# A change to a kernel

A Trainium2 kernel in raw Bass. Each change is traced through the code before it is run; then its result is given, and at the end why.

## The inputs

From the reference program:

~~~python
D_MODEL = 1024
BATCH = 1
SEQ = 1024
DEPTH = 1
DEC_BATCH = 8
DEC_SEQ = 4
PAST_LEN = 2048
PAGE_SIZE = 128
M_HEADS = 4
M_HEAD_DIM = D_MODEL // 8
D_A = M_HEADS * M_HEAD_DIM
CONV_W = 4
M_CHUNK = 128
N_HEADS = 8
HEAD_DIM = D_MODEL // 16
D_B = N_HEADS * HEAD_DIM
KV_GROUPS = 2
HEADS_PER_GROUP = N_HEADS // KV_GROUPS
KV_W = KV_GROUPS * HEAD_DIM
CMP_STRIDE = 16
CMP_BLOCK = 2 * CMP_STRIDE
SLC_BLOCK = 64
N_SELECT = 16
WINDOW = 512
Q_BLOCK = 128
D_FF = -(-8 * D_MODEL // (3 * 256)) * 256
RMS_EPS = 1e-6
NEG = -1e30
BIG = 1e30
SIZES = (2 * D_A, D_A, D_A, M_HEADS, M_HEADS, D_B, KV_W, KV_W, KV_W, KV_W, KV_W, KV_W, 3 * N_HEADS, 2 * D_MODEL)
SPLITS = tuple(int(s) for s in np.cumsum(SIZES)[:-1])
D_IN = sum(SIZES)
kernel_name = "hybrid_mlstm_nsa_decoder_step"
~~~

The reference program's inputs, by name, type and shape:

~~~text
x_prompt: float32 [1, 1024, 1024]
x_sample: float32 [8, 4, 1024]
cache_k_cmp: float32 [1, 160, 128, 2, 64]
cache_v_cmp: float32 [1, 160, 128, 2, 64]
cache_k_slc: float32 [1, 160, 128, 2, 64]
cache_v_slc: float32 [1, 160, 128, 2, 64]
state_k_win: float32 [1, 8, 512, 2, 64]
state_v_win: float32 [1, 8, 512, 2, 64]
state_conv: float32 [1, 8, 3, 1024]
state_C: float32 [1, 8, 4, 128, 128]
state_n: float32 [1, 8, 4, 128]
state_m: float32 [1, 8, 4]
page_table: int32 [8, 16]
norm_mix: float32 [1, 1024]
w_in: float32 [1, 1024, 5408]
b_in: float32 [1, 5408]
conv_w: float32 [1, 4, 1024]
conv_b: float32 [1, 1024]
cmp_pos_k: float32 [1, 32, 64]
cmp_pos_v: float32 [1, 32, 64]
cmp_proj_k: float32 [1, 64, 64]
cmp_proj_v: float32 [1, 64, 64]
m_norm: float32 [1, 512]
w_a: float32 [1, 512, 1024]
w_b: float32 [1, 512, 1024]
w_o: float32 [1, 1024, 1024]
norm_ffn: float32 [1, 1024]
w_ffn_in: float32 [1, 1024, 5632]
w_ffn_out: float32 [1, 2816, 1024]
norm_final: float32 [1024]
~~~

## The kernel

This version passes the check below. Parts that the changes do not touch are left out, as marked.

~~~python
import math
from contextlib import ExitStack
import numpy as np
import concourse.bass as bass
from concourse import mybir
F32 = mybir.dt.float32
I32 = mybir.dt.int32
F32R = mybir.dt.float32r
U32 = mybir.dt.uint32
ALU = mybir.AluOpType
ACT = mybir.ActivationFunctionType
AX = mybir.AxisListType
P = 128
DM = 1024
KD = DM // P
SEQ = 1024
NB, NT = 8, 4
NS_TOK = NB * NT
TOK = SEQ + NS_TOK
QT = SEQ // P
TT = QT + 1
PAST, PAGE = 2048, 128
MH, MD = 4, 128
DA = MH * MD
CW = 4
NH, HD, NG = 8, 64, 2
HG = NH // NG
GD = NG * HD
STRIDE, CBLK = 16, 32
NSUB = PAST // STRIDE
SBLK, NSEL = 64, 16
NBLK = PAST // SBLK + 1
WIN = 512
DFF = 2816
FT = DFF // P
# ... lines 36 to 43 left out
C_AQ, C_KV, C_G, C_MRG = 2056, 2568, 3336, 3360
# ... lines 45 to 47 left out
FFN_RAW = 3
XT = CH // 4
TOKEN_CHUNKS = [(0, 512), (512, 512), (1024, NS_TOK)]
class Chain:
    def __init__(self, eng, sem, start=0):
        self.eng, self.sem, self.n = eng, sem, start
# ... lines 54 to 76 left out
class Compress:
    def __init__(self, k, off, top, spare):
# ... lines 79 to 87 left out
        off = spare
# ... lines 89 to 95 left out
        self.s_x = [k.sem(f"cmp_strides_loaded{i}") for i in range(2)]
# ... lines 97 to 115 left out
    def gather(self, pool, u):
        k = self.k
        if u >= 2:
            pool.wait_ge(self.s_prod, 2 * (u - 1))
        cache = (k.cache_k_cmp, k.cache_v_cmp)[u % 2]
        pool.indirect_dma_start(
            out=self.x[u % 2][:], out_offset=None,
            in_=cache[0].rearrange("q (s j) g d -> (q s) (j g d)", j=STRIDE),
            in_offset=bass.IndirectOffsetOnAxis(ap=k.page_idx[:, u // 2:u // 2 + 1], axis=0))\
            .then_inc(self.s_x[u % 2], 16)
    def load_prompt(self, pool, s_rows, n_rows):
# ... lines 127 to 134 left out
        for kv, src in enumerate((k.o_k_cmp, k.o_v_cmp)):
            pool.dma_start(self.x[u % 2][kv * half_p:(kv + 1) * half_p, :],
                           src[0][0, 0].rearrange("(n j) g d -> n (j g d)", j=STRIDE)).then_inc(self.s_x[u % 2], 16)
    def products(self, dve, u):
        prompt = u == self.NU - 1
        dve.wait_ge(self.s_x[u % 2], 16 * (u // 2 + 1) + 16 * prompt)
# ... lines 141 to 199 left out
class ChunkGates:
# ... lines 201 to 299 left out
    def arguments(self, dve):
# ... lines 301 to 305 left out
        last = self.run[:, P - 1:P]
# ... lines 307 to 311 left out
        dve.tensor_tensor(self.drop[:], self.start[:], last, ALU.subtract).then_inc(self.s_args, 1)
# ... lines 313 to 382 left out
def stage_project(k):
    nc, ps = k.nc, k.ps
    KB, NRAW, NSPLIT, LEAD = 4, 2, 3, 2
# ... lines 386 to 390 left out
    NBK = NJ * PER
# ... lines 392 to 397 left out
    off = k.RING_OFF
    hT_h, hT_l = k.at("fm_hT_h", off, [P, KD, TOK], F32R), k.hT_l
    off += KD * TOK * 4
    raw = [k.at(f"fm_raw{i}", off + i * KB * 512, [P, KB, P]) for i in range(NRAW)]
    off += NRAW * KB * 512
    w_h = [k.at(f"fm_w_h{i}", off + 2 * i * KB * 512, [P, KB, P], F32R) for i in range(NSPLIT)]
    w_l = [k.at(f"fm_w_l{i}", off + (2 * i + 1) * KB * 512, [P, KB, P], F32R) for i in range(NSPLIT)]
# ... lines 405 to 410 left out
    off = k.AT_OFF + 2 * TOK * 4
# ... lines 412 to 426 left out
    s_x = [k.sem(f"x_loaded{i}") for i in range(3)]
# ... lines 428 to 431 left out
    s_raw = [k.sem(f"fm_raw_full{i}") for i in range(NRAW)]
    s_wh, s_wl, s_used = k.sem("fm_w_h"), k.sem("fm_w_l"), k.sem("fm_block_used")
# ... lines 434 to 442 left out
    def w_cols(j, kt):
        w_in = k.w_in[0].rearrange("(k p) n -> p k n", p=P)[:, kt:kt + KB]
        kind, i = feats[j]
# ... lines 446 to 463 left out
        kind, i = feats[j]
        if kind in ("ks", "kw"):
# ... lines 466 to 469 left out
    with nc.Block() as block:
        @block.sync
        def _(sp):
            xp = k.x_prompt[0].rearrange("(t p) d -> p t d", p=P)
            for n, (a, b) in enumerate(lots):
                sp.dma_start(x_all[:, a:b, :], xp[:, a:b, :]).then_inc(s_x[n], 16)
            sp.dma_start(x_all[0:NS_TOK, QT, :], k.x_sample.rearrange("b t d -> (b t) d")).then_inc(s_x[2], 16)
            def load(n):
                if n >= NRAW:
                    sp.wait_ge(s_wl, n - NRAW + 1)
                for cols, src in w_cols(n // PER, n % PER * KB):
                    sp.dma_start(raw[n % NRAW][:, :, cols], src).then_inc(s_raw[n % NRAW], 16)
# ... lines 482 to 505 left out
            for n in range(NRAW, NBK):
# ... lines 507 to 510 left out
                if NBK - 24 <= n < NBK - 8 and n % 2 == 0:
                    part, kd = (n - NBK + 24) // 8, (n - NBK + 24) % 8
                    sp.wait_ge((s_xh, s_xl)[part], KD)
# ... lines 514 to 522 left out
                if n == JO * PER + 4:
                    sp.wait_ge(s_tail_evac, 8)
                    sp.dma_start(k.o_conv[0][0, 0], tail[0:CW - 1, :]).then_inc(s_tail_out, 16)
                    for b in range(NB):
                        first = CW - 1 + NT * b + 1
                        sp.dma_start(k.o_conv[1][0, b], tail[first:first + CW - 1, :]).then_inc(s_tail_out, 16)
# ... lines 529 to 537 left out
        def _(pool):
# ... lines 539 to 551 left out
            def split(n):
                pool.wait_ge(s_wh, n + 1)
                pool.tensor_tensor(w_l[n % NSPLIT][:], raw[n % NRAW][:], w_h[n % NSPLIT][:].bitcast(F32), ALU.subtract)\
                    .then_inc(s_wl, 1)
# ... lines 556 to 567 left out
        def _(act):
# ... lines 569 to 581 left out
            ):
                act.dma_start(rows[first:first + n, :], src).then_inc(s_rows, 16)
# ... lines 584 to 589 left out
            for tt in range(TT):
                if tt in (0, 2, 5):
                    n = (0, 2, 5).index(tt)
                    act.wait_ge(s_x[n], 32 if n == 2 else 16)
# ... lines 594 to 600 left out
            def split(n):
                if n >= NBK:
                    return
                act.wait_ge(s_raw[n % NRAW], full_at[n])
                if n >= NSPLIT:
                    act.wait_ge(s_used, n - NSPLIT + 1)
                act.copy(w_h[n % NSPLIT][:], raw[n % NRAW][:]).then_inc(s_wh, 1)
# ... lines 608 to 701 left out
        def _(dve):
# ... lines 703 to 713 left out
            dve.tensor_scalar(k.rstd_x[:], k.ss_x[:], 1.0 / DM, EPS, ALU.mult, ALU.add).then_inc(s_rstd, 1)
# ... lines 715 to 725 left out
            dve.scalar_tensor_tensor(k.page_idx[:], page_rows[:], 8.0, scratch[:], ALU.mult, ALU.add).then_inc(s_idx, 1)
# ... lines 727 to 783 left out
        def _(pe):
# ... lines 785 to 821 left out
            for n in range(NBK):
# ... lines 823 to 828 left out
                pe.wait_ge(s_wl, n + 1)
# ... lines 830 to 858 left out
    nc, ps = k.nc, k.ps
    V1 = MD + 1
    off = k.SPARE_OFF
# ... lines 862 to 873 left out
    off = k.WORK_OFF
# ... lines 875 to 917 left out
    S = QT
# ... lines 919 to 1269 left out
class SampleTables:
    def __init__(self, k):
        self.half, self.wa = NB // 2, WIN // P
        self.rows = NH * NT
        off = k.KT_OFF
# ... lines 1275 to 1278 left out
        self.same = k.at("same_token", off, [P, P])
# ... lines 1280 to 1284 left out
        self.before = k.at("block_before", off, [P, NBLK, NBLK])
        off += NBLK * NBLK * 4
        assert off <= k.CMP_OFF
        off = k.ROWS_OFF
        self.rel = k.at("slc_distance", off, [P, PAST])
        off += PAST * 4
# ... lines 1291 to 1298 left out
        self.head_hot, self.a_iota, self.win_mask = col("row_head", NH), col("a_iota", self.wa), col("win_mask", self.wa)
# ... lines 1300 to 1305 stand in the diff
        pool.iota(self.ids[:], pattern=[[0, 1]], base=0, channel_multiplier=1).then_inc(self.s_iota, 1)
# ... lines 1307 to 1311 left out
        pool.iota(self.rel_c[:], pattern=[[STRIDE, P]], base=CBLK - 1 - PAST, channel_multiplier=0, **io)
        pool.iota(self.rel[:], pattern=[[1, STRIDE], [STRIDE, NSUB]], base=-PAST, channel_multiplier=0, **io)
# ... lines 1314 to 1357 left out
def stage_nsa_prompt(k):
    nc, ps = k.nc, k.ps
    NCB = SEQ // STRIDE - 1
    LW = k.LW
    WT = LW // P
    SLEN = SEQ + LW + HD
    NS, NPT, NTB, LAG = 2 * HG, 4, 3, 2
    off = k.CMP_END
# ... lines 1366 to 1374 left out
    part = k.at("out_part", off, [P, HG * P])
    off += HG * P * 4
    assert off <= k.TOP
    off = k.ATTN_OFF
# ... lines 1379 to 1384 left out
    assert k.SPARE_OFF + 8192 <= k.HT_OFF
# ... lines 1386 to 1391 left out
    assert off <= k.ROWS_OFF
    batches = [(0, qt) for qt in range(QT)] + [(1, qt) for qt in reversed(range(QT))]
    NBAT = len(batches)
# ... lines 1395 to 1399 left out
    def key_tiles(qt):
        first = max(0, qt - WT + 1)
        return ([(SLC, kt, kt * P, P) for kt in range(qt + 1)]
                + [(WINB, kt, SEQ + (kt - first) * P, P) for kt in range(first, qt + 1)]
                + [(CMP, 0, SEQ + LW, NCB)])
    tiles = [(b, n, t) for b, (_, qt) in enumerate(batches) for n, t in enumerate(key_tiles(qt))]
    first_tile = [min(x for x, t in enumerate(tiles) if t[0] == b) for b in range(NBAT)] + [len(tiles)]
    def steps_at(b, n):
        count = first_tile[b + 1] - first_tile[b]
# ... lines 1409 to 1414 stand in the diff
    s_slc, s_win, s_cmp = k.sem("slc_scaled"), k.sem("win_scaled"), k.sem("cmp_scaled")
# ... lines 1416 to 1418 left out
    s_qh, s_q, s_last = k.sem("queries_h"), k.sem("queries"), k.sem("new_keys_kept")
# ... lines 1420 to 1427 left out
    with nc.Block() as block:
        @block.gpsimd
        def _(pool):
# ... lines 1431 to 1445 left out
            for b, (g, qt) in enumerate(batches):
                own, other = own_rows(g), other_rows(g)
# ... lines 1448 to 1453 stand in the diff
                pool.tensor_copy(q_hh[b % 2][other], src).then_inc(s_qh, 1)
                pool.wait_ge(s_qh, 2 * (b + 1))
                pool.tensor_tensor(q_l0[b % 2][own], src, q_hh[b % 2][own].bitcast(F32), ALU.subtract).then_inc(s_q, 1)
                pool.wait_ge(s_q, b + 1)
                if b:
                    scale_win_cmp(b - 1)
                if b == NBAT - 1:
                    k.sample.build(pool)
                if b == 0:
                    pool.tensor_copy(k.kT_last[:], k.kT[:, :, SEQ:TOK]).then_inc(s_last, 1)
                    pool.wait_ge(s_last, 1)
            scale_win_cmp(NBAT - 1)
        @block.tensor
        def _(pe):
# ... lines 1468 to 1481 left out
            def scores_win_cmp(u):
# ... lines 1483 to 1486 left out
                first, keys = max(0, qt - WT + 1) * P, (qt + 1) * P
                for a in range(0, keys - first, 512):
                    m = min(512, keys - first - a)
                    ks = k.keys_hl[g][1][:, first + a:first + a + m]
# ... lines 1491 to 1536 left out
        def _(act):
# ... lines 1538 to 1552 left out
            def high_part(x):
                b, n, (_, _, _, m) = tiles[x]
                act.wait_ge(s_turn, x + 1)
                if x >= NPT:
                    act.wait_ge(s_pv, x - NPT + 1)
                act.copy(pt_h[x % NPT][0:m, :], ps[0:m, 4 + x % NTB, :]).then_inc(s_ph, 1)
            def out_part(b):
                g, _ = batches[b]
                act.wait_ge(s_pv, first_tile[b + 1])
                if b:
                    act.wait_ge(s_out, b)
                act.copy(part[own_rows(g), :], ps[other_rows(g), 7, :]).then_inc(s_part, 1)
# ... lines 1565 to 1579 left out
        def _(dve):
            link = Chain(dve, s_chain)
            def room(u):
                b = u // HG
                if b >= 2:
                    dve.wait_ge(s_turn, first_tile[b - 1])
# ... lines 1586 to 1635 left out
            def out_sum(b):
# ... lines 1637 to 1639 left out
                dve.tensor_tensor(k.bT[own, :, qt * P:(qt + 1) * P], ps[own, 7, :].rearrange("p (i q) -> p i q", i=HG),
                                  part[own, :].rearrange("p (i q) -> p i q", i=HG), ALU.add).then_inc(s_out, 1)
# ... lines 1642 to 1650 left out
            for x, (b, n, _) in enumerate(tiles):
# ... lines 1652 to 1654 left out
                    if s == 5:
                        factors(u - 1)
# ... lines 1657 to 1663 stand in the diff
def stage_nsa_samples(k):
    nc, ps = k.nc, k.ps
    HALF = NB // 2
    R = NH * NT
    ROW = STRIDE * GD
    NC = NSUB - 1
    SLC, SNEW, WINC, WNEW, CMP = 0, PAST, PAST + NS_TOK, PAST + NS_TOK + WIN, PAST + 2 * NS_TOK + WIN
    WA = WIN // P
    t = k.sample
    q_pad, new_bias, same, token_of, rel_c, before, rel = (t.q_pad, t.new_bias, t.same, t.token_of, t.rel_c, t.before,
# ... lines 1674 to 1682 stand in the diff
    off = k.QK_OFF
# ... lines 1684 to 1691 stand in the diff
    off += WIN * 4
    xw = [k.at(f"window_rows{i}", off + i * 2048, [P, WA, GD]) for i in range(2)]
    off += 4096
    NTILE = STRIDE + WA + 3
# ... lines 1696 to 1699 left out
    off += WIN * 4
    row_gates = k.at("row_gates", off, [P, 2, 3])
# ... lines 1702 to 1708 stand in the diff
        t = k.at(name, off, [P, n], dtype)
        off += (n * 4 + 31) // 32 * 32
# ... lines 1711 to 1714 left out
    part, imp, rank = col("block_part", NBLK), col("importance", NBLK), col("block_rank", NBLK)
    drop, o_rows = col("block_drop", NBLK), col("out_rows", GD)
    assert off <= k.TOP
    gt = k.at("block_gt", pt_off, [P, NBLK, NBLK])
    eq = k.at("block_eq", pt_off + (NBLK * NBLK * 4 + 31) // 32 * 32, [P, NBLK, NBLK])
# ... lines 1720 to 1728 stand in the diff
    s_tables = k.sem("s_tables_ready")
    s_neg, s_exp, s_pb, s_ranked = k.sem("s_neg_ready"), k.sem("s_exps"), k.sem("s_blocks_ready"), k.sem("s_ranked")
# ... lines 1731 to 1734 left out
    KLOTS = (STRIDE + WA) // 4
    ptiles = ([(SLC + j * P, P) for j in range(STRIDE)] + [(WINC + a * P, P) for a in range(WA)]
# ... lines 1737 to 1743 left out
    for h in range(2):
        points.append(("cmp", h, 0, 0))
        for b in range(HALF):
            points += [("imp", h, b, 0)] * (b == 2) + [("key", h, b, n) for n in range(KLOTS)] + [("score", h, b, 0)]
# ... lines 1748 to 1750 left out
    def units_at(kind, h, b, n):
        if h == 0 and b == 0 and kind in ("cmp", "key", "score"):
# ... lines 1753 to 1757 left out
    for i, point in enumerate(points):
        last = all(units_at(*q) == 0 for q in points[i + 1:])
        unit0.append(UNITS if last else min(UNITS, unit0[-1] + units_at(*point)))
    def blocks_done(i):
        return range(unit0[i] // KB, unit0[i + 1] // KB)
    with nc.Block() as block:
        @block.sync
        def _(sp):
            w_in = k.w_in[0].rearrange("(k p) n -> p k n", p=P)
# ... lines 1767 to 1776 left out
            def gate_weights(m):
                if m >= NBLOCK:
                    return
                if m >= NW:
                    sp.wait_ge(s_wl, m - NW + 1)
                c, kt = C_MRG + m // 2 * P, m % 2 * KB
                sp.dma_start(w_raw[m % NW][:], w_in[:, kt:kt + KB, c:c + P]).then_inc(s_wraw[m % NW], 16)
            windows(0)
            windows(1)
            gate_weights(0)
# ... lines 1787 to 1794 stand in the diff
                if kind in ("score", "value"):
                    windows(2 * HALF * h + HALF * (kind == "value") + b + 2)
                for m in blocks_done(i):
                    gate_weights(m + 2 * NW)
            sp.wait_ge(s_wused, NBLOCK)
            for kd in range(0, KD, 2):
# ... lines 1801 to 1806 stand in the diff
        @block.gpsimd
        def _(pool):
            def gather(n):
                h, kv, b = loads[n]
                if n >= NX:
                    pool.wait_ge(s_slc_used, n - NX + 1)
                cache = (k.cache_k_slc, k.cache_v_slc)[kv]
                pool.indirect_dma_start(
                    out=x[n % NX][:].rearrange("p j x -> p (j x)"), out_offset=None,
                    in_=cache[0].rearrange("q (s j) g d -> (q s) (j g d)", j=STRIDE),
                    in_offset=bass.IndirectOffsetOnAxis(ap=k.page_idx[:, HALF * h + b:HALF * h + b + 1], axis=0))\
                    .then_inc(s_x[n % NX], 16)
            def remainder(m):
                if m >= NBLOCK:
                    return
# ... lines 1822 to 1835 stand in the diff
                        gather(used + NX)
                for m in blocks_done(i):
                    remainder(m + NW)
        @block.tensor
        def _(pe):
            lot = [0]
            def turn(tiles):
# ... lines 1843 to 1845 left out
                for c, (src, rows, m) in enumerate(tiles):
# ... lines 1847 to 1849 left out
            def evacuated(x_):
# ... lines 1851 to 1867 stand in the diff
                if h:
# ... lines 1869 to 1876 left out
            def block_sums(h):
                evacuated(lot[0] - 1)
                pe.wait_ge(s_pb, h + 1)
                pe.matmul(ps[:, 6, 0:NBLK], same[:], part[:], start=True, stop=True).then_inc(s_turn, 1)
                lot[0] += 1
            def keys(h, b, n):
                load = 2 * HALF * h + b
                if n < KLOTS - 1:
                    if n == 0:
                        pe.wait_ge(s_x[load % NX], 16 * (load // NX + 1))
                    turn([(x[load % NX][:, 4 * n + c, :], P, P) for c in range(4)])
# ... lines 1888 to 1890 left out
            def scores(h, b):
                bb, rows, x0 = HALF * h + b, slice(R * b, R * (b + 1)), lot[0] - KLOTS
                for c in range(PAST // 512):
# ... lines 1894 to 1909 left out
            def values(h, b):
# ... lines 1911 to 1913 left out
                pe.wait_ge(s_x[n % NX], 16 * (n // NX + 1))
# ... lines 1915 to 1945 left out
        def evacuate(eng, copy, which, h, n):
# ... lines 1947 to 1968 left out
            if a + 4 <= STRIDE + WA:
                copy(pt[:, a:a + 4, :].rearrange("p c q -> p (c q)"), src).then_inc(s_ev[which], 1)
                return
            for c, (_, m) in enumerate(ptiles[a:a + 4]):
# ... lines 1973 to 1975 left out
        def _(act):
            def high_part(m):
                if m >= NBLOCK:
                    return
                act.wait_ge(s_wraw[m % NW], 16 * (m // NW + 1))
                if m >= NW:
                    act.wait_ge(s_wused, m - NW + 1)
                act.copy(w_h[m % NW][:], w_raw[m % NW][:]).then_inc(s_wh, 1)
            def gate(f):
# ... lines 1985 to 1997 stand in the diff
                                   accum_out=sums[:, 2:3]).then_inc(s_exp, 1)
                elif kind == "key":
# ... lines 2000 to 2002 left out
                elif kind == "soft" and n:
                    act.wait_ge(s_neg, 2 * h + 2)
# ... lines 2005 to 2010 left out
                for m in blocks_done(i):
                    if m % 2:
                        gate(m // 2)
                    high_part(m + NW)
        @block.vector
        def _(dve):
# ... lines 2017 to 2019 left out
            for h in range(2):
# ... lines 2021 to 2024 left out
                dve.tensor_scalar(neg_tops[:, 2:3], tops[:, 2:3], -1.0, None, ALU.mult).then_inc(s_neg, 1)
# ... lines 2026 to 2063 left out
                dropped = drop[:, 0:NBLK - 1].unsqueeze(1).unsqueeze(3).to_broadcast(
                    [P, STRIDE, NBLK - 1, SBLK // STRIDE])
                dve.tensor_tensor(by_block, by_block, dropped, ALU.add)
                first = score[:, WINC:WNEW].rearrange("p (a n) -> p a n", a=WA)[:, :, 0]
                link(dve.tensor_tensor(first, first, win_mask[:], ALU.add))
                dve.tensor_reduce(tops[:, 0:1], score[:, SLC:SNEW + NS_TOK], AX.X, ALU.max)
                link(dve.tensor_reduce(tops[:, 1:2], score[:, WINC:WNEW + NS_TOK], AX.X, ALU.max))
                dve.tensor_scalar(neg_tops[:, 0:2], tops[:, 0:2], -1.0, None, ALU.mult).then_inc(s_neg, 1)
# ... lines 2072 to 2080 left out
                dve.tensor_copy(o_rows[:], ps[:, 4, 0:GD]).then_inc(s_o, 1)
# ... lines 2082 to 2089 left out
def stage_merge(k):
    nc, ps = k.nc, k.ps
# ... lines 2092 to 2098 stand in the diff
    a_l, a_h = k.at("aT_l", k.AT_OFF, [P, MH, TOK], F32R), k.at("aT_h", k.VA_OFF + act_bytes, [P, MH, TOK], F32R)
    assert k.VA_OFF + 2 * act_bytes <= k.AT_OFF
    off = k.QK_OFF
    GT = 512
    GH = (TOK - GT) // 2
# ... lines 2104 to 2108 left out
    w_h = [k.at(f"merge_w_h{i}", off + 2 * i * KB * 512, [P, KB, P], F32R) for i in range(NSPLIT)]
    w_l = [k.at(f"merge_w_l{i}", off + (2 * i + 1) * KB * 512, [P, KB, P], F32R) for i in range(NSPLIT)]
    off += 2 * NSPLIT * KB * 512
    assert off <= k.TOP
    off = k.SPARE2_OFF
    sig = [k.at(f"merge_sigmoid{i}", off + i * TOK * 4, [P, TOK]) for i in range(2)]
    tmp = k.at("merge_product", off + 2 * TOK * 4, [P, NCH, CH])
    assert off + 3 * TOK * 4 <= k.HB_OFF
    k.ffn_raw = [k.at(f"ffn_raw{i}", k.ROWS_OFF + i * KD * 512, [P, KD, P]) for i in range(FFN_RAW)]
    k.s_ffn_raw = [k.sem(f"ffn_raw_full{i}") for i in range(FFN_RAW)]
    off = k.ROWS_OFF + FFN_RAW * KD * 512
    x_rows = k.at("x_rows", off, [P, TT, DM])
    off += TT * DM * 4
    ss = k.at("x1_square_sums", off, [P, TOK])
    square = [k.at(f"x1_square{i}", off + (1 + i) * TOK * 4, [P, TOK]) for i in range(2)]
    assert off + 3 * TOK * 4 <= k.QK_OFF
# ... lines 2125 to 2131 left out
    NBK = len(blocks)
    ends = [src in "ab" or kt0 == KB for src, kt0, _ in blocks]
    product = [sum(ends[:n]) for n in range(NBK)]
    n_dma, full_at = [0] * NRAW, []
# ... lines 2136 to 2145 stand in the diff
    s_sq, s_ss, s_tot, s_rs = k.sem("x1_squared"), k.sem("x1_summed"), k.sem("x1_totals"), k.sem("x1_roots")
    s_ms = k.sem("x1_mean_squares")
# ... lines 2148 to 2156 left out
    with nc.Block() as block:
        @block.sync
        def _(sp):
            w_in = k.w_in[0].rearrange("(k p) n -> p k n", p=P)
# ... lines 2161 to 2166 stand in the diff
                cols = slice(f * P, (f + 1) * P)
                if src == "b":
                    for g in range(NG):
                        sp.dma_start(slot[g * HD:(g + 1) * HD], w_b[g, :, :, cols]).then_inc(full, 16)
                elif src == "a":
                    sp.dma_start(slot[:], w_a[:, :, cols]).then_inc(full, 16)
                elif src == "o":
                    sp.dma_start(slot[:], w_o[:, kt:kt + KB, cols]).then_inc(full, 16)
                else:
                    c = C_MRG + (src == "gate_b") * DM + f * P
                    sp.dma_start(slot[:], w_in[:, kt:kt + KB, c:c + P]).then_inc(full, 16)
# ... lines 2178 to 2183 left out
        def _(pool):
            for f in range(KD):
                pool.wait_ge(s_mul, 2 * (f + 1))
# ... lines 2187 to 2189 left out
            for i in range(XG):
                cols = slice(i * DM // XG, (i + 1) * DM // XG)
                pool.dma_start(x_rows[:, 0:QT, cols], xp[:, :, cols]).then_inc(s_x[i], 16)
                pool.dma_start(x_rows[0:NS_TOK, QT, cols], k.x_sample.rearrange("b t d -> (b t) d")[:, cols])\
                    .then_inc(s_x[i], 16)
# ... lines 2195 to 2200 left out
        def _(act):
            def split(n):
                if n >= NBK:
                    return
                act.wait_ge(s_raw[n % NRAW], full_at[n])
# ... lines 2206 to 2211 stand in the diff
                act.copy(a_h[:, kd, :], k.aT[:, kd, :]).then_inc(s_xh, 1)
            for n, (src, _, f) in enumerate(blocks[:NM]):
# ... lines 2214 to 2216 left out
                        act.copy(b_h[:, kd, :], k.bT[:, kd, :]).then_inc(s_xh, 1)
                if src.startswith("gate") and ends[n]:
# ... lines 2219 to 2229 stand in the diff
                act.copy(y_h[:, kd, :], y[:, kd, :]).then_inc(s_xh, 1)
            def square_tile(f):
# ... lines 2232 to 2235 left out
            for f in range(KD):
                for j, (a, m) in enumerate(TOKEN_CHUNKS):
# ... lines 2238 to 2248 left out
        def _(dve):
            def split(n):
# ... lines 2251 to 2253 left out
                dve.tensor_tensor(w_l[n % NSPLIT][:], raw[n % NRAW][:], w_h[n % NSPLIT][:].bitcast(F32), ALU.subtract)\
# ... lines 2255 to 2262 left out
            for n, (src, _, f) in enumerate(blocks[:NM]):
                split(n + LEAD)
                if n == 0:
                    for kd in range(HG):
                        split_operand(k.bT, b_h, b_l, kd, MH + kd)
# ... lines 2268 to 2274 stand in the diff
                    else:
                        if f:
                            dve.wait_ge(s_y, f)
                        dst = tmp[:]
                    dve.tensor_tensor(dst, sig[part][:].rearrange("p (c n) -> p c n", c=NCH), banks(product[n]), ALU.mult)\
                       .then_inc(s_mul, 1)
# ... lines 2281 to 2290 left out
            for c in range(NCH):
                dve.wait_ge(s_tot, c + 1)
                dve.tensor_scalar(k.rs[:, chunk(c)], ps[:, c, 0:CH], 1.0 / DM, EPS, ALU.mult, ALU.add).then_inc(s_ms, 1)
# ... lines 2294 to 2297 left out
        def _(pe):
# ... lines 2299 to 2302 left out
            for n, (src, kt0, f) in enumerate(blocks):
                p = product[n]
                if kt0 == 0:
                    if src.startswith("gate") and p:
                        pe.wait_ge(s_sig, 2 * f + int(src == "gate_b"))
                    elif src in "ab" and p > 1:
                        pe.wait_ge(s_mul, 2 * f + int(src == "b"))
                    elif src == "o" and f < 2:
                        pe.wait_ge(s_sig, 2 * KD)
                        pe.wait_ge(s_mul, 2 * KD)
# ... lines 2313 to 2323 left out
                if src == "o" and kt0 == 0:
                    if f % (KD // XG) == 0:
                        pe.wait_ge(s_x[f // (KD // XG)], 32)
# ... lines 2327 to 2338 left out
def stage_ffn(k):
    nc, ps = k.nc, k.ps
    HT = TOK // 2
    HC = HT // 2
    KB = KD
    NRAW, NSPLIT, LEAD = FFN_RAW, 3, 2
    raw, s_raw = k.ffn_raw, k.s_ffn_raw
    off = k.ROWS_OFF + NRAW * KB * 512
# ... lines 2347 to 2350 left out
    w_h = [k.at(f"ffn_w_h{i}", off + 2 * i * KB * 512, [P, KB, P], F32R) for i in range(NSPLIT)]
    w_l = [k.at(f"ffn_w_l{i}", off + (2 * i + 1) * KB * 512, [P, KB, P], F32R) for i in range(NSPLIT)]
    off += 2 * NSPLIT * KB * 512
    assert off <= k.TOP
    off = k.SPARE2_OFF + TOK * 4
# ... lines 2356 to 2368 left out
    NBK = len(blocks)
# ... lines 2370 to 2372 left out
    s_silu, s_mul, s_ah, s_al, s_x2 = (k.sem("silu_done"), k.sem("act_multiplied"), k.sem("act_h_ready"),
# ... lines 2374 to 2380 left out
    with nc.Block() as block:
        @block.sync
        def _(sp):
            w_gu = k.w_ffn_in[0].rearrange("(k p) n -> p k n", p=P)
            w_down = k.w_ffn_out[0].rearrange("(k p) n -> p k n", p=P)
            for n, (hf, src, kt, m, f) in enumerate(blocks):
                if n < NRAW:
                    continue
                sp.wait_ge(s_l, n - NRAW + 1)
# ... lines 2390 to 2394 left out
                sp.dma_start(raw[n % NRAW][:, 0:m, :], w).then_inc(s_raw[n % NRAW], 16)
# ... lines 2396 to 2409 left out
        def _(act):
            def split(n):
# ... lines 2412 to 2414 left out
                act.wait_ge(s_raw[n % NRAW], 16 * (n // NRAW + 1))
                if n >= NSPLIT:
                    act.wait_ge(s_used, n - NSPLIT + 1)
                act.copy(w_h[n % NSPLIT][:, 0:m, :], raw[n % NRAW][:, 0:m, :]).then_inc(s_h, 1)
# ... lines 2419 to 2421 left out
            def act_high(u):
                act.wait_ge(s_mul, u + 1)
# ... lines 2424 to 2444 left out
        def _(dve):
            def split(n):
# ... lines 2447 to 2450 left out
                dve.tensor_tensor(w_l[n % NSPLIT][:, 0:m, :], raw[n % NRAW][:, 0:m, :],
                                  w_h[n % NSPLIT][:, 0:m, :].bitcast(F32), ALU.subtract).then_inc(s_l, 1)
# ... lines 2453 to 2471 left out
            for n, (hf, src, kt, m, f) in enumerate(blocks):
                split(n + LEAD)
                u = FT * hf + f
                if src == "up":
                    dve.wait_ge(s_silu, u + 1)
                    dve.wait_ge(s_used, n + 1)
                    dve.tensor_tensor(two(gu[u % 2][:]), two(gu[u % 2][:]), pair(4 * (f % 2) + 2), ALU.mult)\
                       .then_inc(s_mul, 1)
# ... lines 2480 to 2488 left out
        def _(pe):
            for n, (hf, src, kt0, m, f) in enumerate(blocks):
                u = FT * hf + f
                pe.wait_ge(s_l, n + 1)
                if src == "down":
                    if kt0 == 0:
                        if f < 4:
                            pe.wait_ge(s_mul, FT * (hf + 1) - (1 if f < 2 else 0))
# ... lines 2497 to 2502 left out
                else:
                    if src == "gate" and f >= 2:
                        pe.wait_ge(s_mul, u - 1)
# ... lines 2506 to 2510 left out
                for kt in range(m):
                    if src == "gate" and f == 0:
                        pe.wait_ge(s_h2b if hf else s_h2, kt + 1)
                    last = kt0 + kt == (FT if src == "down" else KD) - 1
# ... lines 2515 to 2517 left out
def stage_final(k):
    nc, ps = k.nc, k.ps
    NX = TOK // XT
    off = k.ROWS_OFF
# ... lines 2522 to 2532 left out
    with nc.Block() as block:
# ... lines 2534 to 2572 left out
        def _(dve):
            dve.wait_ge(s_w, 16)
            n_out = 0
            for t in range(NX):
                r = rs[0:XT, t:t + 1]
                dve.wait_ge(s_ss, t + 1)
                dve.tensor_scalar(r, ss[0:XT, t:t + 1], 1.0 / DM, EPS, ALU.mult, ALU.add).then_inc(s_rs, 1)
# ... lines 2580 to 2586 left out
class Kit:
    BASE = 16512
    def __init__(self, nc, ctx):
        self.nc, self.ctx, self.low, self.stage_sems = nc, ctx, 0, []
    def at(self, name, offset, shape, dtype=F32):
        return self.nc.alloc_sbuf_tensor_at(name, shape, dtype, offset=self.BASE + offset)
# ... lines 2593 to 2600 left out
    def sem(self, name):
        s = self.nc.alloc_semaphore(name)
        self.stage_sems.append(s)
        return s
# ... lines 2605 to 2608 left out
    HT_OFF = 15136
    ROWS_OFF = HT_OFF + KD * TOK * 4
    KT_OFF = ROWS_OFF + TT * R_END * 4
    VA_OFF = KT_OFF + 4 * TOK * 4
    AQ_OFF = VA_OFF + (TT * MH * (MD + 1) * 4 + 31) // 32 * 32
    AT_OFF = AQ_OFF + HG * TOK * 4
# ... lines 2615 to 2619 left out
    CMP_END = QK_OFF + (HD + GD) * 4
# ... lines 2621 to 2624 left out
def build(nc, ins, outs):
    with ExitStack() as ctx:
        k = Kit(nc, ctx)
        (k.x_prompt, k.x_sample, k.cache_k_cmp, k.cache_v_cmp, k.cache_k_slc, k.cache_v_slc, k.state_k_win,
         k.state_v_win, k.state_conv, k.state_C, k.state_n, k.state_m, k.page_table, k.norm_mix, k.w_in, k.b_in,
         k.conv_w, k.conv_b, k.cmp_pos_k, k.cmp_pos_v, k.cmp_proj_k, k.cmp_proj_v, k.m_norm, k.w_a, k.w_b, k.w_o,
# ... lines 2631 to 2633 left out
            tuple(outs[2 + 2 * n:4 + 2 * n]) for n in range(10)]
        k.ps = ctx.enter_context(nc.psum_tensor("banks", [P, 8, 512], F32))
# ... lines 2636 to 2641 stand in the diff
        k.decay = k.sb("decay", [P, MH, QT + NB])
        k.neg_m, k.q_p = k.sb("neg_m", [MH * QT, P]), k.sb("gates_by_chunk", [P, P])
        k.neg_m_s, k.q_s = k.sb("neg_m_samples", [MH, NS_TOK]), k.sb("gates_samples", [P, NS_TOK])
        k.kc_p, k.vc_p = k.sb("kcT_prompt", [P, HD]), k.sb("vc_prompt", [P, GD])
        k.gates, k.page_idx = k.sb("branch_gates", [P, TT, NH, 3]), k.sb("page_idx", [P, NB], I32)
# ... lines 2647 to 2653 stand in the diff
        assert k.HB_OFF + 2 * KD * (TOK - 512) * 4 <= k.ROWS_OFF
        k.hT_copy = nc.dram_tensor("hT_copy", [2, P, KD, TOK], F32, kind="Internal").ap()
        k.rows = k.at("token_rows", k.ROWS_OFF, [P, TT, R_END])
        k.kT = k.at("kT_slc_win", k.KT_OFF, [P, 2, TOK])
        k.kc_s = k.at("kcT_samples", k.CMP_OFF, [P, NB, P])
        k.vc_s = k.at("vc_samples", k.CMP_OFF + NB * P * 4, [P, NB, GD])
        k.v_aug = k.at("v_and_ones", k.VA_OFF, [P, TT, MH, MD + 1])
        k.aq = k.at("nsa_qT", k.AQ_OFF, [P, HG, TOK])
# ... lines 2662 to 2665 left out
        k.x1 = k.at("x1T", k.HT_OFF, [P, KD, TOK])
# ... lines 2667 to 2672 left out
_INS = ["x_prompt", "x_sample", "cache_k_cmp", "cache_v_cmp", "cache_k_slc", "cache_v_slc", "state_k_win",
        "state_v_win", "state_conv", "state_C", "state_n", "state_m", "page_table", "norm_mix", "w_in", "b_in",
        "conv_w", "conv_b", "cmp_pos_k", "cmp_pos_v", "cmp_proj_k", "cmp_proj_v", "m_norm", "w_a", "w_b", "w_o",
        "norm_ffn", "w_ffn_in", "w_ffn_out", "norm_final"]
_OUTS = [(1, SEQ, DM), (NB, NT, DM)]
# ... lines 2678 to 2699 left out
~~~

## The check

Each version is built for the chip and then run in the instruction-level simulator with its race detector on. The run must end, and the outputs must be finite and agree with the reference within bounds. A version can fail by a data race, a semaphore race, a deadlock, NaN or inf, wrong values, a read of memory that it has not written, or a refusal by the build. The simulator fills memory that was never written with NaN and refuses most reads of bytes that still belong to an earlier tile.

## Change 1, to the kernel above

~~~diff
--- before.py
+++ after.py
@@ -1300,6 +1300,13 @@
         self.tmp, self.tmp2 = col("row_tmp", 32), col("row_tmp2", 32)
         assert off <= k.ROWS_OFF + QT * R_END * 4
         self.s_iota, self.s_pool = k.sem("s_iotas"), k.sem("s_chain_pool")
+        self.rows0 = k.at("sample_rows0", k.HT_OFF, [P, STRIDE, GD])
+        self.s_rows0 = k.sem("sample_rows_loaded0")
+    def gather_first(self, k, pool):
+        pool.indirect_dma_start(
+            out=self.rows0[:].rearrange("p j x -> p (j x)"), out_offset=None,
+            in_=k.cache_k_slc[0].rearrange("q (s j) g d -> (q s) (j g d)", j=STRIDE),
+            in_offset=bass.IndirectOffsetOnAxis(ap=k.page_idx[:, 0:1], axis=0)).then_inc(self.s_rows0, 16)
     def build(self, pool):
         link = Chain(pool, self.s_pool)
         io = dict(allow_small_or_imprecise_dtypes=True)
@@ -1409,6 +1416,9 @@
         if b + 1 == NBAT:
             return []
         return [s for s in range(2 * HG) if s * count * 3 // (8 * HG) == n]
+    def factors_at(b):
+        count = first_tile[b + 1] - first_tile[b]
+        return max((2 * HG - 1) * count * 3 // (8 * HG) + 1, count - 4)
     k.sample = SampleTables(k)
     s_a, s_b = k.sem("slc_scores"), k.sem("win_cmp_scores")
     s_ta, s_tb = k.sem("slc_biased"), k.sem("win_cmp_biased")
@@ -1448,6 +1458,8 @@
                 src = k.aq[own, :, qt * P:(qt + 1) * P]
                 if b >= 2:
                     pool.wait_ge(s_b, HG * (b - 1))
+                if b == QT + 1:
+                    k.sample.gather_first(k, pool)
                 pool.tensor_copy(q_hh[b % 2][own], src).then_inc(s_qh, 1)
                 if b % QT < 2:
                     pool.memset(q_l0[b % 2][other].bitcast(F32), 0.0)
@@ -1657,7 +1669,7 @@
                 low_part(x)
                 if b and n == LAG - 1:
                     out_sum(b - 1)
-                if x + 1 == first_tile[b + 1] and b + 1 < NBAT:
+                if n == factors_at(b) and b + 1 < NBAT:
                     factors((b + 2) * HG - 1)
             k.sample.fill_rows(k, dve, link)
             out_sum(NBAT - 1)
@@ -1674,9 +1686,10 @@
                                                            t.rel)
     slope, head_hot, win_mask = t.slope, t.head_hot, t.win_mask
     GT = 512
-    h_a = [k.at(f"hT_first_{part}", k.HT_OFF + n * KD * GT * 4, [P, KD, GT], F32R) for n, part in enumerate("hl")]
     assert 2 * KD * GT * 4 <= k.ROWS_OFF - k.HT_OFF
     KB, NW, NBLOCK = 4, 2, 4 * KD
+    k.merge_raw = [k.at(f"merge_raw{i}", k.ROWS_OFF + i * KB * 512, [P, KB, P]) for i in range(5)]
+    assert 4 * KB * 512 <= PAST * 4
     w_h = [k.at(f"early_w_h{i}", k.SPARE_OFF + i * 4096, [P, KB, P], F32R) for i in range(NW)]
     w_l = [k.at(f"early_w_l{i}", k.SPARE_OFF + i * 4096 + 2048, [P, KB, P], F32R) for i in range(NW)]
     assert k.SPARE_OFF + NW * 4096 <= k.HT_OFF
@@ -1684,8 +1697,14 @@
     score = k.at("sample_scores", off, [P, CMP + P])
     off += (CMP + P) * 4
     NX = 4
-    x = [k.at(f"sample_rows{i}", (off if i < 2 else k.AQ_OFF) + i % 2 * ROW * 4, [P, STRIDE, GD]) for i in range(NX)]
-    off += 2 * ROW * 4
+    x = [t.rows0, k.at("sample_rows1", off, [P, STRIDE, GD]), k.at("sample_rows2", k.AQ_OFF, [P, STRIDE, GD]),
+         k.at("sample_rows3", k.AQ_OFF + ROW * 4, [P, STRIDE, GD])]
+    off += ROW * 4
+    places = [k.HT_OFF + 8192 * (n + 1) for n in range(3)] + [off]
+    off += 8192
+    h_a = [k.at(f"hT_first{n}", places[n], [P, KD // 2, GT], F32R) for n in range(4)]
+    def h_first(part, kd):
+        return h_a[2 * part + kd // 4][:, kd % 4, :]
     kt = k.at("sample_kT", off, [P, PAST])
     off += PAST * 4
     ktw = k.at("sample_kwT", off, [P, WIN])
@@ -1702,7 +1721,7 @@
     off += 32
     w_raw = [k.at(f"early_w_raw{i}", off + i * KB * 512, [P, KB, P]) for i in range(NW)]
     off += NW * KB * 512
-    sig = [k.at(f"early_sigmoid{i}", off + i * GT * 4, [P, GT]) for i in range(2)]
+    sig = [k.at(f"early_gate{i}", off + i * GT * 4, [P, GT]) for i in range(2)]
     off += 2 * GT * 4
     def col(name, n=1, dtype=F32):
         nonlocal off
@@ -1720,9 +1739,9 @@
     assert 2 * NBLK * NBLK * 4 + 64 <= NTILE * P * 4
     s_chain, s_zero = k.sem("s_chain"), k.sem("s_zeroed")
     s_wraw = [k.sem(f"early_w_raw_full{i}") for i in range(NW)]
-    s_wh, s_wl, s_wused, s_ha = k.sem("early_w_h"), k.sem("early_w_l"), k.sem("early_w_used"), k.sem("hT_first_loaded")
-    s_sig, s_sig_out = k.sem("early_sigmoids"), [k.sem(f"early_sigmoids_stored{i}") for i in range(2)]
-    s_x = [k.sem(f"sample_rows_loaded{i}") for i in range(NX)]
+    s_wh, s_wl, s_wused, s_ha = k.sem("early_w_h"), k.sem("early_w_l"), k.sem("early_w_used"), [k.sem(f"hT_first_loaded{i}") for i in range(4)]
+    s_sig, s_sig_out = k.sem("early_gates"), [k.sem(f"early_gates_stored{i}") for i in range(2)]
+    s_x = [t.s_rows0] + [k.sem(f"sample_rows_loaded{i}") for i in range(1, NX)]
     s_xw = [k.sem(f"window_rows_loaded{i}") for i in range(2)]
     s_turn, s_scores, s_cmp_scores = k.sem("s_k_turned"), k.sem("s_scores_done"), k.sem("s_cmp_scores")
     s_ev = [k.sem("s_turn_evac_act"), k.sem("s_turn_evac_dve")]
@@ -1787,8 +1806,8 @@
             gate_weights(1)
             for kd in range(0, KD, 2):
                 for part in range(2):
-                    sp.dma_start(h_a[part][:, kd:kd + 2, :].bitcast(F32), k.hT_copy[part, :, kd:kd + 2, 0:GT])\
-                      .then_inc(s_ha, 16)
+                    sp.dma_start(h_a[2 * part + kd // 4][:, kd % 4:kd % 4 + 2, :].bitcast(F32),
+                                 k.hT_copy[part, :, kd:kd + 2, 0:GT]).then_inc(s_ha[kd // 2], 16)
             gate_weights(2)
             gate_weights(3)
             for i, (kind, h, b, n) in enumerate(points):
@@ -1801,6 +1820,16 @@
                 for part in range(2):
                     sp.dma_start(k.h_b[part][:, kd:kd + 2, :].bitcast(F32), k.hT_copy[part, :, kd:kd + 2, GT:])\
                       .then_inc(s_hb, 16)
+            sp.wait_ge(s_neg, 4)
+            for n in range(4):
+                f, kt = 0, n % 2 * KB
+                if n == 2:
+                    sp.dma_start(k.merge_raw[n][:], k.w_a[0].rearrange("(k p) n -> p k n", p=P)[:, :, 0:P])\
+                      .then_inc(k.merge_raw_full[n], 16)
+                else:
+                    c = C_MRG + (n == 3) * DM
+                    sp.dma_start(k.merge_raw[n][:], w_in[:, kt if n < 2 else 0:(kt if n < 2 else 0) + KB, c:c + P])\
+                      .then_inc(k.merge_raw_full[n], 16)
             sp.wait_ge(s_hb, 16 * KD)
             for i in range(2):
                 sp.wait_ge(s_sig_out[i], 16 * KD)
@@ -1822,14 +1851,16 @@
                 pool.wait_ge(s_wh, m + 1)
                 pool.tensor_tensor(w_l[m % NW][:], w_raw[m % NW][:], w_h[m % NW][:].bitcast(F32), ALU.subtract)\
                     .then_inc(s_wl, 1)
-            for n in range(NX):
-                gather(n)
+            gather(1)
             pool.memset(padded[:], 0.0).then_inc(s_zero, 1)
             pool.iota(rel_w[:], pattern=[[1, WA], [WA, P]], base=-WIN, channel_multiplier=0,
                       allow_small_or_imprecise_dtypes=True).then_inc(s_tables, 1)
-            remainder(0)
-            remainder(1)
             for i, (kind, h, b, n) in enumerate(points):
+                if (kind, h, b, n) == ("key", 0, 0, 2):
+                    remainder(0)
+                    remainder(1)
+                    gather(2)
+                    gather(3)
                 if kind in ("score", "value"):
                     used = 2 * HALF * h + HALF * (kind == "value") + b
                     if used + NX < len(loads):
@@ -1851,17 +1882,17 @@
                 pe.wait_ge(s_ev[x_ % 2], evacs(x_ % 2, x_) + 1)
             def gate_unit(u):
                 m, kt = u // KB, u % KB
-                if u == 0:
-                    pe.wait_ge(s_ha, 16 * KD)
                 if kt == 0:
                     pe.wait_ge(s_wl, m + 1)
                     if m % 2 == 0 and m:
                         pe.wait_ge(s_sig, m // 2)
                 kd = m % 2 * KB + kt
+                if u < KD and kd % 2 == 0:
+                    pe.wait_ge(s_ha[kd // 2], 32)
                 first, last = kd == 0, kd == KD - 1
-                pe.matmul(ps[:, 7, 0:GT], w_l[m % NW][:, kt, :], h_a[0][:, kd, :], start=first, stop=False)
-                pe.matmul(ps[:, 7, 0:GT], w_h[m % NW][:, kt, :], h_a[1][:, kd, :], start=False, stop=False)
-                mm = pe.matmul(ps[:, 7, 0:GT], w_h[m % NW][:, kt, :], h_a[0][:, kd, :], start=False, stop=last)
+                pe.matmul(ps[:, 7, 0:GT], w_l[m % NW][:, kt, :], h_first(0, kd), start=first, stop=False)
+                pe.matmul(ps[:, 7, 0:GT], w_h[m % NW][:, kt, :], h_first(1, kd), start=False, stop=False)
+                mm = pe.matmul(ps[:, 7, 0:GT], w_h[m % NW][:, kt, :], h_first(0, kd), start=False, stop=last)
                 if kt == KB - 1:
                     mm.then_inc(s_wused, 1)
             def compressed(h):
@@ -1985,13 +2016,14 @@
                 act.wait_ge(s_wused, 2 * f + 2)
                 if f >= 2:
                     act.wait_ge(s_sig_out[f % 2], 16 * (f // 2))
-                act.activation(sig[f % 2][:], ps[:, 7, 0:GT], ACT.Sigmoid,
+                act.activation(sig[f % 2][:], ps[:, 7, 0:GT], ACT.Identity,
                                bias=k.cols[:, k.c_b_mrg + f:k.c_b_mrg + f + 1]).then_inc(s_sig, 1)
                 act.wait_ge(s_sig, f + 1)
-                act.dma_start(k.sig_copy[f], sig[f % 2][:]).then_inc(s_sig_out[f % 2], 16)
-            high_part(0)
-            high_part(1)
+                act.dma_start(k.gate_copy[f], sig[f % 2][:]).then_inc(s_sig_out[f % 2], 16)
             for i, (kind, h, b, n) in enumerate(points):
+                if (kind, h, b, n) == ("key", 0, 0, 2):
+                    high_part(0)
+                    high_part(1)
                 if kind == "cmp":
                     act.wait_ge(s_neg, 2 * h + 1)
                     act.activation(score[:, CMP:CMP + NC], score[:, CMP:CMP + NC], ACT.Exp, bias=neg_tops[:, 2:3],
@@ -2092,7 +2124,7 @@
     KB = 4
     NRAW, NSPLIT, LEAD = 5, 3, 2
     act_bytes = HG * TOK * 4
-    raw = [k.at(f"merge_raw{i}", k.ROWS_OFF + i * KB * 512, [P, KB, P]) for i in range(NRAW)]
+    raw = k.merge_raw
     free = k.ROWS_OFF + NRAW * KB * 512
     b_l, b_h = k.at("bT_l", k.VA_OFF, [P, HG, TOK], F32R), k.at("bT_h", free, [P, HG, TOK], F32R)
     assert free + act_bytes <= k.VA_OFF
@@ -2136,10 +2168,10 @@
     for n, (src, _, _) in enumerate(blocks):
         n_dma[n % NRAW] += NG if src == "b" else 1
         full_at.append(16 * n_dma[n % NRAW])
-    s_raw = [k.sem(f"merge_raw_full{i}") for i in range(NRAW)]
+    s_raw = k.merge_raw_full
     s_h, s_l, s_used = k.sem("w_h_ready"), k.sem("w_l_ready"), k.sem("w_block_used")
     s_xh, s_xl = k.sem("operand_h_ready"), k.sem("operand_l_ready")
-    s_early = [k.sem(f"early_sigmoid_loaded{i}") for i in range(2)]
+    s_early = [k.sem(f"early_gate_loaded{i}") for i in range(2)]
     s_sig, s_mul, s_y = k.sem("merge_sigmoids"), k.sem("merge_products"), k.sem("y_ready")
     s_x = [k.sem(f"x_cols_loaded{i}") for i in range(XG)]
     s_xt, s_xt_copied, s_x1 = k.sem("x_turned"), k.sem("xT_copied"), k.sem("x1_ready")
@@ -2161,6 +2193,8 @@
             w_a, w_o = (w[0].rearrange("(k p) n -> p k n", p=P) for w in (k.w_a, k.w_o))
             w_b = k.w_b[0].rearrange("(g i d) n -> g d i n", g=NG, i=HG)
             for n, (src, kt, f) in enumerate(blocks):
+                if n < 4:
+                    continue
                 if n >= NRAW:
                     sp.wait_ge(s_l, n - NRAW + 1)
                 slot, full = raw[n % NRAW], s_raw[n % NRAW]
@@ -2206,6 +2240,14 @@
                 if n >= NSPLIT:
                     act.wait_ge(s_used, n - NSPLIT + 1)
                 act.copy(w_h[n % NSPLIT][:], raw[n % NRAW][:]).then_inc(s_h, 1)
+            def early_gate(g):
+                if g >= 2 * KD:
+                    return
+                f, part = g // 2, g % 2
+                if f:
+                    act.wait_ge(s_mul, g - 1)
+                act.dma_start(sig[part][:, 0:GT], k.gate_copy[part * KD + f]).then_inc(s_early[part], 16)
+            early_gate(0)
             for n in range(LEAD):
                 split(n)
             for kd in range(MH):
@@ -2219,11 +2261,13 @@
                     part = int(src == "gate_b")
                     if f:
                         act.wait_ge(s_mul, 2 * f - 1 + part)
-                    act.dma_start(sig[part][:, 0:GT], k.sig_copy[part * KD + f]).then_inc(s_early[part], 16)
+                    act.wait_ge(s_early[part], 16 * (f + 1))
+                    act.activation(sig[part][:, 0:GT], sig[part][:, 0:GT], ACT.Sigmoid)
                     act.wait_ge(s_used, n + 1)
                     col = k.c_b_mrg + part * KD + f
                     act.activation(sig[part][:, GT:].rearrange("p (c n) -> p c n", c=2), gate_banks(product[n]),
                                    ACT.Sigmoid, bias=k.cols[:, col:col + 1]).then_inc(s_sig, 1)
+                    early_gate(2 * f + part + 1)
             act.wait_ge(s_used, LAST_GATE)
             for kd in range(KD):
                 act.wait_ge(s_y, kd + 1)
@@ -2268,7 +2312,6 @@
                 if src in "ab":
                     part = int(src == "b")
                     dve.wait_ge(s_sig, 2 * f + part + 1)
-                    dve.wait_ge(s_early[part], 16 * (f + 1))
                     dve.wait_ge(s_used, n + 1)
                     if part == 0:
                         dst = y[:, f, :].rearrange("p (c n) -> p c n", c=NCH)
@@ -2636,6 +2679,7 @@
         (k.rows_stored, k.staged_stored, k.cmp_stored, k.hT_stored, k.windows_stored, k.tail_stored, k.m_stored,
          k.states_stored) = [ctx.enter_context(nc.semaphore(f"{name}_stored")) for name in
                              ("rows", "staged", "cmp_rows", "hT", "windows", "tail", "m", "states")]
+        k.merge_raw_full = [ctx.enter_context(nc.semaphore(f"merge_raw_full{i}")) for i in range(5)]
         k.y_stored = [ctx.enter_context(nc.semaphore(f"y_stored{i}")) for i in range(3)]
         place_constants(k)
         k.gate_cols = k.sb("gate_cols", [P, TT, 4, MH])
@@ -2647,7 +2691,7 @@
         k.n_rows = k.sb("n_rows", [NB * MH + MH, P])
         k.SPARE_OFF = k.low
         k.hT_l = k.at("hT_l", k.HT_OFF, [P, KD, TOK], F32R)
-        k.sig_copy = nc.dram_tensor("sigmoid_copy", [2 * KD, P, 512], F32, kind="Internal").ap()
+        k.gate_copy = nc.dram_tensor("gate_copy", [2 * KD, P, 512], F32, kind="Internal").ap()
         k.HB_OFF = k.HT_OFF - 1024
         k.h_b = [k.at(f"hT_rest_{part}", k.HB_OFF + n * KD * (TOK - 512) * 4, [P, KD, TOK - 512], F32R)
                  for n, part in enumerate("hl")]
~~~

### Trace

1. The diff in order.
- SampleTables: `rows0` at `k.HT_OFF` (16·128·4 = 8192 bytes), `s_rows0`, and `gather_first`.
- stage_nsa_prompt: `factors_at(b)`. Pool gathers at b == QT+1 = 9. DVE runs the last `factors` of a batch at a new tile index.
- stage_nsa_samples, memory: `h_a` becomes four quarters, `x[0]` is `t.rows0`, and `k.merge_raw` sits at ROWS_OFF. `s_ha` becomes four semaphores.
- SP: h_a loads are re-indexed, and four merge weight loads follow `wait_ge(s_neg, 4)`.
- Pool and ACT: `remainder`/`high_part` 0 and 1 and gathers 2 and 3 move to point ("key",0,0,2).
- PE: `s_ha` waits are per pair of kd. ACT gate: Identity replaces Sigmoid, stored to `gate_copy`.
- stage_merge: blocks 0..3 are skipped on SP, ACT loads and sigmoids the early gates, and DVE's `s_early` wait is removed.
- build: `merge_raw_full` and `gate_copy`.

2. Sample stage memory. The HT region is 8·1056·4 = 33792 bytes. rows0 takes 0..8192 and h_a[0..2] take 8192..32768, so they fit. In the later region, two x buffers (16384) become one x buffer plus h_a[3] (8192+8192), so every later `off` is unchanged. Each h_a quarter is [P,4,512], 8192 bytes. The first DMAs, kd=0, go to h_a[0] and h_a[2], columns 0:2. kd=6 goes to h_a[1] and h_a[3], columns 2:4. `h_first(part, kd)` reads the same indices. Closed.

3. `s_ha[kd // 2]` gets two increments of 16, and PE waits for 32 at even kd while u < 8. u=0 waits s_ha[0], u=2 s_ha[1], u=6 s_ha[3]. 32 is the full sum of both DMAs, so no partial count can pass. Units u ≥ 8 reuse loaded data. Closed.

4. Does the h_b load overwrite x[0] too early? h_b[0] starts at HT_OFF−1024 and is 8·544·4 = 17408 bytes, so it covers rows0. The last user of slot 0 is load 12, which is values(1,0). SP waits `s_wused` for NBLOCK, but units could run out before that point, since `units_at` is left out. The SP loop itself gives another bound: at ("value",1,1) it calls `windows(8+4+1+2)` = windows(15). That call refills window slot 1, so it must follow the use of load 13 by values(1,1), later on PE than values(1,0). PE matmuls complete in program order, as the Trainium skill's TensorE page states. The body of `windows` is left out, but there are two xw slots and sixteen loads, so a refill wait is needed by the kernel that passes. h_b therefore comes after the last read of x[0].

5. The early gather. At b=9 Pool has passed `s_b >= 4·8 = 32`, so the win/cmp score units of batches 0..7, all of group 0, are finished. Batch 8 onward uses group 1. What lies at HT_OFF in the prompt stage is in left-out lines; the placement after exactly this wait fits buffers of group 0 only, but this cannot be proved. The first load is (h=0, keys, b=0), page_idx column 0, cache_k_slc: the source `gather(0)` would form.

6. Count of s_x[0]: the prompt gather brings 16 and PE key(0,0,0) waits 16·(0//4+1) = 16. gather(4) brings 32, then 48 and 64. Pool no longer calls gather(0), so there is no double count. Is `s_rows0` cleared between stages? The clearing code is left out. `k.s_ffn_raw` is made with `k.sem` in merge and waited for in ffn at 16·(n//NRAW+1), with blocks n < NRAW not loaded there. That shows a stage boundary that `k.sem` crosses, though not this particular one. It remains a residual risk.

7. The moved splits. KLOTS = 20/4 = 5, so point ("key",0,0,2) exists. Pool runs gather(1), the memset and the iota, then reaches it with no wait. ACT reaches it after cmp and key lots 0 and 1, which need x[0] and PE but no h_a. SP issues gate_weights 0, 1 and all h_a before `gate_weights(2)` waits for s_wl 1. If PE had a gate unit before lot 0, PE would wait for s_wl while ACT waits for PE. `units_at` treats exactly h=0, b=0, cmp/key/score separately, and its result is left out. Gathers 2 and 3 sit behind remainder(1), whose raw weights SP issued already, and they are first needed at key(0,2). No cycle in the printed lines.

8. `factors_at` must stay below count and after step 7. WT is left out; with 5 window tiles, the counts for qt 0..7 are 3,5,7,9,11,12,13,14.
- Count 3: 63//32+1 = 2.
- Count 5: 105//32+1 = 4.
- Count 7: 147//32+1 = 5.
- Count 9: 6.
- Count 11: 231//32+1 = 8.
- Counts 12, 13, 14: 8, 9, 10.
All are below count, so each call runs once. Step s=7 sits one tile or more earlier. For counts 3 and 5 the tile is the last one, as before the change. Those tight batches already have a one-tile gap, so the earlier calls ask ACT for no shorter lead than that. Closed as far as printed.

9. Merge weights loaded early. They overwrite `rel`, 8192 bytes at ROWS_OFF; slots 0..3 are exactly 4·2048 = 8192. Slot 4 is not written there. Two s_neg increments per half make 4, and the fourth is issued on DVE after the h=1 maxima of the biased scores, the purpose of `rel`. Contents: n=0,1 gate_a kt 0 and 4; n=2 w_a columns 0:128, whose 512 rows give four k-tiles; n=3 gate_b kt 0. That matches gate_a, gate_a, a, gate_b if the left-out block list has that order. The waits `2 * f + int(src == "gate_b")` and `2 * f + int(src == "b")` agree with it. Counts: each slot 0..3 has 16, which is full_at for n<4. `merge_raw_full` is a context semaphore, outside stage_sems.

10. Early gates in merge. `early_gate(g)` waits s_mul ≥ g−1, and the previous product on sig[part] is index g−2. g=2 waits 1 and g=15 waits 14. ACT waits `s_early[part]` for 16·(f+1), with one load in flight per part, so the count is unambiguous. The in-place sigmoid carries no increment. Can DVE read it early? DVE waits for s_sig, raised by the next ACT instruction. The ACT queue is strict FIFO by the Trainium skill's PSUM page, and no other ACT instruction reads those 512 columns. The two activations write disjoint columns.

11. Does that wait close a cycle? At gate_a of f=1, block 7, ACT waits s_mul 2, which is product b of f=0, block 5. ACT has issued splits through block 9. DVE at block 5 needs s_sig 2, given at block 4. At gate_b, block 10, g=4 waits s_mul 3, block 8, already split. For f=7, g=16 returns. No cycle.

12. Values: Identity with the bias pointer stores z+b in fp32, and the later Sigmoid with default bias and scale gives the same result. SP waits `s_sig_out` 16·8 before the stage ends, so gate_copy is complete before merge reads it.

13. Weighing. No printed line yields a fault. The riskiest new access is the DMA into rows0 while the prompt stage runs. It rests on `pool.wait_ge(s_b, HG * (b - 1))` with b=9 ending group 0. Its semaphore crossing the boundary and the zero units before key lot 2 are left-out details. The reuse of HT by h_b is closed by windows(15). The forecast is a pass, with the residual risk in those hidden lines.

Verdict before the run: it passes the check (chance of passing: 77 in 100).

### Result

The version failed with a data race.

~~~text
RaceCondition: Serialization hazard (Pool instruction with Q7 core 4 reading SBUF partitions 64-79 then Pool instruction with Q7 core 0 reading SBUF partitions 64-79): the earlier instruction completes at semaphore $118 >= 16 and engine Pool has only waited for $118 >= 0 when the current instruction issues; two Q7 cores both reading, or both writing, the same 16 SBUF partitions at the same time can corrupt data and hang the Pool engine (seen on trn2 hardware). Make the Pool engine wait for the earlier instruction's completion before it issues the current one.
Earlier instruction:
I-5379 :  PL DMACopy out=[dt.float32@sample_rows0_5203_set:[[2048, 128], [1, 2048]]] in=[dt.float32@in_cache_k_slc_dram_set:[[2048, 1280], [1, 2048]], dt.int32@page_idx_65_set:[[8, 128], [1, 1]], R[Pool_last_index_5377]] queue=qPoolDynamic mode=Copy oob_is_err=True cce_op=AluOpType.bypass single_packet=False ant_dge_precooked=False  update:S[sample_rows_loaded0]+=16
Current instruction:
I-5380 :  PL TensorCopy out=[dt.float32r@queries_hh1_5166_set+32768:[[512, 64], [1, 512]]] in=[dt.float32@nsa_qT_75_set+271104:[[4224, 64], [1056, 4], [1, 128]]]  update:S[queries_h]++1
~~~

## Trying a fix

The message pairs two Pool instructions. The earlier one is the gather into `sample_rows0`, whose Q7 core 4 reads partitions 64-79 of `page_idx`. The current one is the `q_hh` copy, whose source starts at partition 64. In a Pool compute instruction the cores are counted from the operand's start partition, so core 0 reads 64-79 there. At b = QT + 1 = 9 the group is 1, and `gather_first` stands directly before that copy. Its completion, $118 >= 16, is never awaited by Pool, which has waited only for 0. The call added by the change set this off. The repair has to supply a wait between the two. A wait directly after the call also covers the later half-height copies and `scale_win_cmp`. In the sample stage, the printed Pool operands near the gathers are whole tiles, which likely keep the cores aligned.

~~~diff
--- before.py
+++ after.py
@@ -1461,4 +1461,5 @@
                 if b == QT + 1:
                     k.sample.gather_first(k, pool)
+                    pool.wait_ge(k.sample.s_rows0, 16)
                 pool.tensor_copy(q_hh[b % 2][own], src).then_inc(s_qh, 1)
                 if b % QT < 2:
~~~

The gather is the first increment of `s_rows0`, so 16 is its full count, and Pool copies nothing before it arrives. The gather waits for no later Pool work, so the new wait closes no cycle. `gather(4)` raises the semaphore only after this wait, and PE still finds 16 for load 0. What remains is the use of `HT_OFF` in the prompt stage, the semaphore's passage to the sample stage, and the moved splits, any of which the first fault may have hidden. Chance of passing: 77 in 100.

The patched version passed the check.

The pass confirms that awaiting the gather's full completion cures the reported overlap of two Q7 cores; the patched version was not run on a chip. The early gather stays, but Pool's batch 9 query work no longer overlaps it. No other engine gets a new wait, but whatever waits for the `s_qh` or `s_q` counts that Pool raises from batch 9 on now also comes after the gather. The moved sample gathers passed as part of the whole, and no run tested that hunk alone.

## Why change 1 failed

Two Q7 cores must not both read, or both write, the same 16 partitions at once, which is the rule the message states. Why two Pool instructions can overlap is on the Trainium skill's GPSIMD page: consecutive Pool instructions are no barrier between cores, and what holds the next one back is a wait on the earlier one's semaphore. A chip can be harmed too, since the hazard is real on trn2, with corruption or a hung Pool engine. Before the change the gathers stood in the sample stage, where the printed followers, `padded[:]` and the iota into `rel_w[:]`, are whole tiles, most likely starting at partition 0 like the gather.

The trace in hindsight. Step 5 is where the fault was missed. It tested the wait `s_b >= 4·8`, the source and, as far as printed, the bytes at HT_OFF, but not the next instruction on Pool.

The printed code gave the warning. `page_idx[:, 0:1]` spans all partitions, batch 9 is `(1, 6)`, and `src` takes only the rows `own` of `k.aq`. The body of `own_rows` is left out, but separate `own` and `other` rows suggest halves, and the message confirms the start: 271104 = 64·4224 + 6·128.

Step 7 has the same gap: it followed waits around `gather(1)` and the memset, not start partitions. No fault is reported there, and those hunks stay unchanged in the patched version. Step 13 named the DMA into rows0 as the riskiest access, yet rested it on `s_b`, which orders earlier work of another engine and nothing after the gather. Its forecast of a pass is false, and its sentence that no printed line yields a fault overlooks the gather printed directly before a copy of the `own` rows with no wait between them.

To carry over. For two Pool instructions with no wait for the earlier one's completion between them, compare the partitions and start partitions of their operands, the index operand of a gather included. Where different Q7 cores would both read, or both write, the same 16 partitions, a wait on the earlier instruction's full completion or an explicit drain is needed.
